# A change to a kernel

A Trainium2 kernel in raw Bass. Each change is traced through the code before it is run; then its result is given, and at the end why.

## The inputs

From the reference program:

~~~python
D_MODEL = 1024
BATCH = 1
SEQ = 512
DEPTH = 2
WINDOWS = (128, 512, 2048)
DILATIONS = (1, 4, 16)
N_GROUPS = 3
HEADS_PER_GROUP = 8
HEAD_DIM = 128
N_ATTN_HEADS = N_GROUPS * HEADS_PER_GROUP
ATTN_OUT_WIDTH = HEADS_PER_GROUP * HEAD_DIM
QKV_WIDTH = N_GROUPS * 3 * HEADS_PER_GROUP * HEAD_DIM
NUM_BUCKETS = 32
MAX_DISTANCE = 2048
LRU_WIDTH = D_MODEL
LRU_BLOCKS = 4
LRU_BLOCK_WIDTH = LRU_WIDTH // LRU_BLOCKS
LRU_CONV_WIDTH = 4
LRU_C = 8.0
D_FF = 3 * D_MODEL
FFN_CONV_WIDTH = 3
RMS_EPS = 1e-6
NEG_INF = -1e30
N_ATTN_LAYERS = (DEPTH + 1) // 2
N_LRU_LAYERS = DEPTH // 2
HEAD_DIM_2 = 64
Q_BLOCK = 128
ROPE_THETA = 10000.0
EPS = 1e-6
NSA_HEADS = 8
NSA_KV_GROUPS = 2
NSA_CMP_LEN = 32
NSA_CMP_STRIDE = 16
NSA_CMP_HIDDEN = 128
NSA_SEL_LEN = 64
NSA_SEL_TOPK = 16
NSA_WINDOW = 512
FORCE_SCORE = 1e9
NSA_WIDTH = NSA_HEADS * HEAD_DIM_2
NSA_KV_WIDTH = NSA_KV_GROUPS * HEAD_DIM_2
FOX_HEADS = 8
FOX_WIDTH = FOX_HEADS * HEAD_DIM_2
MEM_LEN = 256
MEM_HEADS = 4
N_BRANCH = 3
def setup_inputs(seed=0):
    out = dict(first_inputs(seed))
    for name, value in second_inputs(seed + 1).items():
        if name != "x":
            out[name + "_2"] = value
    return out
def setup_inputs(seed=0):
    import zlib
    import numpy as np
    out = dict(_drawn_inputs(seed))
    spreads = {}
    factors = {'lru_ga_b': 8.0,
     'lru_gx_b': 8.0,
     'mem_2': 2.729,
     'norm_g_2': 6.051,
     'mem_norm_g_2': 8.0,
     'nsa_q_norm_2': 8.0,
     'nsa_k_norm_2': 8.0,
     'cmp_pe_k_2': 8.0,
     'cmp_w1_k_2': 3.739,
     'cmp_w2_k_2': 3.663,
     'cmp_pe_v_2': 8.0,
     'fox_q_norm_2': 8.0,
     'fox_k_norm_2': 8.0,
     'mem_q_norm_2': 8.0,
     'mem_k_norm_2': 8.0}
    for name, (base, spread) in spreads.items():
        noise = np.random.default_rng([zlib.crc32(name.encode()), seed]).standard_normal(out[name].shape)
        drawn = base * np.exp(spread * noise) if base else spread * noise
        out[name] = __import__('jax').numpy.asarray(drawn.astype(out[name].dtype))
    for name, factor in factors.items():
        out[name] = (out[name] * factor).astype(out[name].dtype)
    return out
~~~

## The kernel

This version passes the check below. Parts that the changes do not touch are left out, as marked.

~~~python
from contextlib import ExitStack
import numpy as np
import concourse.bass as bass
from concourse import mybir
F32 = mybir.dt.float32
F32R = mybir.dt.float32r
BF16 = mybir.dt.bfloat16
I32 = mybir.dt.int32
ACT = mybir.ActivationFunctionType
ALU = mybir.AluOpType
AX_X = mybir.AxisListType.X
P = 128
T = 512
D = 1024
DC = D // P
TT = T // P
FC = 3 * D // P
NEG = -1.0e30
SLOTS = 3
# ... lines 20 to 24 left out
HD = 64
M = 256
MT = M // P
CMP_L, CMP_S = 32, 16
NC = T // CMP_S - 1
LAYER_COLS = 2 * DC + 9 + 2 * CMP_L + P + HD
C_NORM, C_MEMNORM, C_GAINS, C_PE, C_W2 = 0, DC, 2 * DC, 2 * DC + 9, 2 * DC + 9 + 2 * CMP_L
G_NSA_Q, G_CMP_K, G_SEL_K, G_WIN_K, G_FOX_Q, G_FOX_K, G_MEM_Q, G_MEM_K, G_FOX_BIAS = range(9)
# ... lines 33 to 38 stand in the diff
        self.sem, self.n, self.value, self.counted, self.engine = sem, 0, {}, False, None
    def on(self, instruction, key=None, by=1):
        instruction.then_inc(self.sem, by)
        if not self.counted:
            assert self.engine in (None, instruction.name), "events of one semaphore come from one engine"
            self.engine = instruction.name
        self.n += by
        self.value[key] = self.n
        return self.sem, self.n
    def __getitem__(self, key):
        return self.sem, self.value[key] if self.counted else 1
class Signals:
    def __init__(self, nc, ctx):
        self.every = []
        def new(name):
            self.every.append(Signal(ctx.enter_context(nc.semaphore(name))))
            return self.every[-1]
        self.unit_loaded = [new(f"unit_loaded_{s}") for s in range(SLOTS)]
        self.gains_loaded, self.ident_loaded = new("gains_loaded"), new("ident_loaded")
        self.x_loaded = [new(f"x_loaded_{k}") for k in range(DC // 2)]
        self.lru_loaded, self.taps_loaded = new("lru_cols_loaded"), new("taps_loaded")
        self.bias_loaded = [new(f"bias_loaded_{s}") for s in range(2)]
# ... lines 61 to 67 stand in the diff
        self.weighted, self.rows_turned = new("values_weighted"), new("rows_turned")
        self.rotated, self.compressed = new("rotated"), new("compressed")
        self.hi_done, self.squared = new("hi_done"), new("squared")
        self.wide_ready, self.bank_copied = new("factor_wide_ready"), new("bank_copied")
        self.exponentials, self.turned_out = new("exponentials_done"), new("turned_copied_out")
        self.rows_out, self.act_step = new("rows_copied_out"), new("function_applied")
# ... lines 74 to 76 left out
        self.evicted, self.residual_added = new("bank_evicted"), new("residual_added")
        self.squares_added, self.dve_step = new("squares_added"), new("vector_step_done")
        self.biased, self.maximum, self.normalized = new("logits_biased"), new("maximum_found"), new("rows_normalized")
        self.stored, self.roped = new("output_stored"), new("roped")
        self.prepared, self.gate_rows, self.short_turned_out = new("layer_prepared"), new("gate_rows_ready"), new("short_turned_copied_out")
# ... lines 82 to 92 left out
class Area:
    def __init__(self, nc, at):
        self.nc, self.at = nc, at
    def take(self, name, shape, dt=F32):
        size = 2 if dt == BF16 else 4
        for n in shape[1:]:
            size *= n
        step = 512 if size >= 512 else 32
        self.at = -(-self.at // step) * step
        t = self.nc.alloc_sbuf_tensor_at(name, shape, dt, offset=self.at)
        self.at += -(-size // 32) * 32
        return t
# ... lines 105 to 113 left out
    def __init__(self, name, src, gain, hi, lo, sq, r, n_tiles=TT, banks=(7, 6), heads=False):
        self.name, self.src, self.gain, self.hi, self.lo, self.sq, self.r = name, src, gain, hi, lo, sq, r
# ... lines 116 to 120 left out
class Core:
    def __init__(self, nc, ctx, t):
        self.nc, self.t, self.s = nc, t, Signals(nc, ctx)
        self.bank = [ctx.enter_context(nc.psum_tensor(f"bank{b}", [P, T], F32)) for b in range(8)]
        a = Area(nc, 1152)
        self.w_raw = [a.take(f"w_raw{s}", [P, D]) for s in range(SLOTS)]
        self.w_hi = [a.take(f"w_hi{s}", [P, D], F32R) for s in range(SLOTS)]
        self.w_lo = [a.take(f"w_lo{s}", [P, D], F32R) for s in range(SLOTS)]
# ... lines 129 to 139 left out
        self.hi, self.lo = a.take("in_hi", [P, DC, T], F32R), a.take("in_lo", [P, DC, T], F32R)
        self.y, self.acc = a.take("out_y", [P, DC, T]), a.take("out_squares", [P, T])
        self.sq = [a.take(f"square{j}", [P, T]) for j in range(2)]
# ... lines 143 to 166 left out
    def block_two(self, at):
# ... lines 168 to 177 left out
        self.w1 = flat[:, 0:CMP_L * P]
        self.xw = flat[:, CMP_L * P:CMP_L * (P + 2 * NC)].rearrange("p (l n) -> p l n", l=CMP_L)
# ... lines 180 to 189 stand in the diff
        self.mem_scale, self.mem_minus = a.take("mem_scale", [P, 4 * TT]), a.take("mem_minus", [P, 4 * TT])
        a.at = -(-a.at // 512) * 512
        late = a.at
        self.fb = a.take("fox_base_head", [P, 8, T], BF16)
# ... lines 194 to 200 stand in the diff
        ropes = a.at
        self.ep_rope = [a.take(f"ep_rope{j}", [P, T]) for j in range(2)]
        self.group_r = [a.take(f"group_r{j}", [P, 64]) for j in range(5)]
        self.group_m, self.group_a = a.take("group_m", [P, 64]), a.take("group_a", [P, 64])
# ... lines 205 to 215 stand in the diff
        a = Area(self.nc, 195072)
        self.ml, self.mh, self.mem = a.take("mem_lo", [P, DC, M], F32R), a.take("mem_hi", [P, DC, M], F32R), a.take("mem_in", [P, DC, M])
        a = Area(self.nc, 195072)
        self.z_sq = [a.take(f"z_square{j}", [P, T]) for j in range(DC)]
        a = Area(self.nc, 195072)
        self.fox_v, self.fox_k, self.fox_q = (a.take(n, [P, 4, T]) for n in ("fox_v", "fox_k", "fox_q"))
        a = Area(self.nc, 195072 + 2 * 4 * T * 4)
        fox_hi = a.take("fox_o_hi", [P, 4, T], F32R)
        a = Area(self.nc, -(-inner // 512) * 512)
        nsa_hi, mem_hi = a.take("nsa_o_hi", [P, 4, T], F32R), a.take("mem_o_hi", [P, 4, T], F32R)
        self.o_hi = [nsa_hi, fox_hi, mem_hi]
# ... lines 227 to 234 stand in the diff
        self.uh, self.ul = a.take("u_hi", [P, DC, T], F32R), a.take("u_lo", [P, DC, T], F32R)
        assert a.at <= 195072, a.at
    def gain(self, kind, layer):
# ... lines 238 to 255 left out
    for layer in range(2):
# ... lines 257 to 261 left out
    for layer in range(2):
# ... lines 263 to 268 left out
def pe_unit(pe, c, key, jobs):
    assert c.order[c.u] == key, (c.order[c.u], key)
    hi, lo = c.w_hi[c.u % SLOTS], c.w_lo[c.u % SLOTS]
    pe.wait_ge(*c.s.unit_split[c.u])
    for out, tiles, start, stop in jobs:
        for n, (tile, rh, rl) in enumerate(tiles):
# ... lines 275 to 277 left out
            last = pe.matmul(out, lo[:, w], rh, start=False, stop=stop and n == len(tiles) - 1)
# ... lines 279 to 283 left out
def pe_project(pe, c, key, out, hi, lo, k0=0, start=True, stop=True):
    pe_unit(pe, c, key, [(out, [(k, hi[:, k0 + k, :], lo[:, k0 + k, :]) for k in range(DC)], start, stop)])
def pe_together(pe, c, keys, outs, hi, lo, ready):
    first = c.u
    assert c.order[first:first + len(keys)] == keys
    for k in range(DC):
# ... lines 290 to 292 left out
        for u, out in enumerate(outs):
            if k == 0:
                pe.wait_ge(*c.s.unit_split[first + u])
# ... lines 296 to 298 left out
            last = pe.matmul(out, wl[:, w], hi[:, k, :], start=False, stop=k == DC - 1)
# ... lines 300 to 326 left out
def pe_post_begin(pe, c, name):
# ... lines 328 to 330 left out
    pe.wait_ge(*c.s.factor_found["post", name])
    pe_spread(pe, c, c.bank[6], c.narrow[0], TT, ("post", name))
def act_norm_chunk(act, c, z, k):
    c.s.hi_done.on(act.activation(z.hi[:, k, :], z.src[:, k, :], ACT.Copy, scale=z.gain[:, k:k + 1]), (z.name, k))
    if k >= len(z.sq):
        act.wait_ge(*c.s.tokens_summed[z.name, k - len(z.sq)])
# ... lines 337 to 344 left out
def dve_rsqrt(dve, c, r, ss, tmp, scale, factor=None):
    m, a = tmp
    step = c.s.dve_step
# ... lines 348 to 357 left out
    for turn in range(3):
# ... lines 359 to 363 left out
        last = dve.scalar_tensor_tensor(r, a, 1.5, r, ALU.add, ALU.mult)
        if turn < 2 or factor is not None:
            d = step.on(last)
    if factor is not None:
        dve.wait_ge(*d)
        last = dve.tensor_tensor(r, r, factor[0], ALU.mult)
# ... lines 370 to 382 left out
def dve_post_begin(dve, c, name, gain):
    dve.wait_ge(*c.s.tokens_summed["post", name])
    r, m, a = [b[:, 0:TT] for b in c.narrow]
    c.s.factor_found.on(dve_rsqrt(dve, c, r, c.bank[7][:, 0:TT], (m, a), 1.0 / D), ("post", name))
    dve.wait_ge(*c.s.factor_spread["post", name])
    dve_post_scale(dve, c, name, gain, 0)
def dve_post_scale(dve, c, name, gain, k):
    c.s.dve_step.on(dve.scalar_tensor_tensor(c.sq[k % 2][:, :], c.y[:, k, :], gain[:, k:k + 1], c.bank[6][:, :], ALU.mult, ALU.mult), (name, k))
# ... lines 391 to 400 stand in the diff
        act_norm_chunk(act, c, z, k)
    act_norm_wide(act, c, z)
def dve_norm_start(dve, c, z, post=None, gain=None):
    if post:
# ... lines 405 to 414 left out
def pe_out(pe, c, name, keys, hi, lo, banks, pieces=1, ready=None, begun=0):
# ... lines 416 to 422 left out
def act_out(act, c, name, keys, banks, pieces=1):
    for n in range(DC):
        b = c.bank[banks[n % len(banks)]]
        act.wait_ge(*c.s.unit_multiplied[keys[n * pieces + pieces - 1]])
# ... lines 427 to 460 left out
def pe_values_one(pe, c, a, r):
# ... lines 462 to 464 left out
    if r == 0 and a:
        pe.wait_ge(*c.s.stored["attn", a - 1])
    rows = [c.v[s][0][:, j, :] for j in range(TT)] + [c.v[s][1][:, r, :], c.v[s][2][:, r, :]]
# ... lines 468 to 528 left out
def act_attention_one(act, c, z):
    for h in range(HEADS):
# ... lines 531 to 534 left out
        for j in range(9):
            if h == 0 and j == 0:
                act_norm_start(act, c, z, lambda k: c.s.x_loaded[k // 2]["all"])
            if h == HEADS - 1 and j == 0:
                act.wait_ge(*c.s.prepared["decay"])
# ... lines 540 to 560 left out
def dve_softmax_one(dve, c, a, r):
    w, st, bias = c.logit[r % 2], c.stat[r % 2], c.bias[a % 2]
    dve.wait_ge(*c.s.logits_ready[a, r])
# ... lines 564 to 567 left out
    dve_step = c.s.dve_step
# ... lines 569 to 592 left out
        for j, (kind, g) in enumerate(KINDS):
# ... lines 594 to 627 left out
    c.s.act_step.on(act.activation(e, e, ACT.Exp, scale=-1.0), name)
def dve_log_sigmoid(dve, c, out, v, w, name, key):
    e, z2, p = w
    step = c.s.dve_step
    dve.wait_ge(*c.s.act_step[name])
# ... lines 633 to 659 left out
def dve_decay(dve, c):
# ... lines 661 to 664 left out
    dve.wait_ge(*c.s.dve_step["decay"])
    c.s.prepared.on(dve.tensor_scalar(c.rate[:, :], c.rate[:, :], 8.0, None, ALU.mult), "rate")
def pe_ffn(pe, c, layer, z, post):
    pe_post_begin(pe, c, post)
    pe_norm_start(pe, c, z, [("up", layer, 0, 0), ("up", layer, 0, 1), ("up", layer, 1, 0)])
    for n in range(FC):
        for half in range(2):
            if 2 * n + half < 3:
                continue
            if n >= 3:
                pe.wait_ge(*c.s.evicted["up", layer, n - 3, half])
            pe_project(pe, c, ("up", layer, n, half), c.bank[2 * (n % 3) + half][:, :], z.hi, z.lo)
    def ready(q):
# ... lines 678 to 684 stand in the diff
            w = c.taps[:, 8 * FC * layer + 8 * n + 4 * half:8 * FC * layer + 8 * n + 4 * half + 4]
            act.wait_ge(*c.s.evicted["up", layer, n, half])
# ... lines 687 to 689 left out
        act.wait_ge(*c.s.dve_step["conv", layer, n, 0])
        c.s.act_step.on(act.activation(c.cg[s][:, :], c.cg[s][:, :], ACT.Gelu_apprx_tanh), ("gelu", layer, n))
        act.wait_ge(*c.s.dve_step["gated", layer, n])
# ... lines 693 to 699 left out
def dve_ffn(dve, c, layer, z, post, post_gain):
    dve_norm_start(dve, c, z, post, post_gain)
    d = None
    for n in range(FC):
        s = n % 3 % 2
        for half, buf in ((0, c.cg[s]), (1, c.cv[s])):
            raw = c.raw[half]
            w = c.taps[:, 8 * FC * layer + 8 * n + 4 * half:8 * FC * layer + 8 * n + 4 * half + 4]
            dve.wait_ge(*c.s.unit_multiplied["up", layer, n, half])
            if n:
                dve.wait_ge(*c.s.dve_step["conv", layer, n - 1, half])
            c.s.evicted.on(dve.tensor_tensor(raw[:, :], c.bank[2 * (n % 3) + half][:, :], z.wide, ALU.mult), ("up", layer, n, half))
            dve.wait_ge(*c.s.act_step["conv", layer, n, half])
# ... lines 713 to 715 left out
        dve.wait_ge(*c.s.act_step["gelu", layer, n])
        dve.wait_ge(*c.s.dve_step["conv", layer, n, 1])
# ... lines 718 to 725 left out
def pe_lru(pe, c, z, post):
    pe_post_begin(pe, c, post)
    pe_norm_start(pe, c, z, [("lru_in", n) for n in range(3)])
    for n in range(3, DC):
        pe.wait_ge(*c.s.evicted["lru_in", n - 3])
        pe_project(pe, c, ("lru_in", n), c.bank[n % 3][:, :], z.hi, z.lo)
    for b in range(4):
        banks = [c.bank[4 * ((b + 1) % 2) + q] for q in range(4)]
        pe.wait_ge(*c.s.lo_done["lru", 2 * b + 1, "conv"])
        if b == 1:
            pe.wait_ge(*c.s.evicted["lru_in", DC - 1])
        if b >= 2:
            pe.wait_ge(*c.s.act_step["gate", b - 2])
        pe_unit(pe, c, ("lru_gates", b), [(banks[q][:, :], [(2 * q + k, c.sh[:, 2 * b + k, :], c.sl[:, 2 * b + k, :]) for k in range(2)], True, True)
                                          for q in range(4)])
    pe.wait_ge(*c.s.act_step["gate", 3])
# ... lines 742 to 747 left out
    pe_out(pe, c, "lru_out", [("lru_out", n) for n in range(DC)], c.sh, c.sl, (0, 1, 2, 3), begun=2)
def act_lru_parts(act, c, n):
# ... lines 750 to 756 stand in the diff
        c.s.act_step.on(act.activation(c.xb[:, n, :], c.lru_raw[n % 2][:, :], ACT.Identity, scale=w[:, 3:4], bias=w[:, 4:5]), ("conv", n))
        if n >= 1:
# ... lines 759 to 777 left out
    for ch in range(DC):
        act.wait_ge(*c.s.dve_step["root", ch])
# ... lines 780 to 783 left out
    for ch in range(DC):
        act.wait_ge(*c.s.dve_step["gated", ch])
# ... lines 786 to 793 left out
def dve_lru(dve, c, z, post, post_gain):
    dve_norm_start(dve, c, z, post, post_gain)
    step = c.s.dve_step
    for n in range(DC):
        raw, w = c.lru_raw[n % 2], c.lru[:, 8 * n:8 * n + 8]
        dve.wait_ge(*c.s.unit_multiplied["lru_in", n])
        if n >= 2:
            dve.wait_ge(*step["conv", n - 2, 3])
        c.s.evicted.on(dve.tensor_tensor(raw[:, :], c.bank[n % 3][:, :], z.wide, ALU.mult), ("lru_in", n))
        if n >= 1:
            dve_lru_parts(dve, c, n - 1)
        dve.wait_ge(*c.s.act_step["conv", n])
# ... lines 806 to 811 left out
    for ch in range(DC):
        dve.wait_ge(*c.s.act_step["gate_x", ch])
        step.on(dve.tensor_tensor(c.gx[:, ch, :], c.gx[:, ch, :], c.xb[:, ch, :], ALU.mult), ("gated_x", ch))
    for ch in range(DC):
        dve.wait_ge(*c.s.act_step["decay", ch])
# ... lines 817 to 823 left out
    for ch in range(DC):
        if ch < DC // 2:
            dve_lru_gb(dve, c, z, ch)
        dve.wait_ge(*c.s.act_step["sqrt", ch])
# ... lines 828 to 832 left out
    for ch in range(DC):
        dve.wait_ge(*c.s.act_step["gelu", ch])
# ... lines 835 to 840 left out
    def __init__(self, m, kind, dst, gain=None, heads=2, memory=False):
        self.m, self.kind, self.dst, self.gain, self.heads, self.memory = m, kind, dst, gain, heads, memory
        self.n = M if memory else T
        self.tiles = self.n // P
        self.turn, self.group, self.at = 0, None, None
class Group:
    def __init__(self, c, which, every, col):
        self.of = [every[m] for m in which]
        self.heads, self.tiles, self.memory = self.of[0].heads, self.of[0].tiles, self.of[0].memory
        self.w, self.last, self.col = self.heads * self.tiles, which[-1], col
        self.cols = self.w * len(which)
        self.r = c.group_r[col // 64][:, 0:self.cols]
        for i, s in enumerate(self.of):
# ... lines 854 to 860 stand in the diff
        for m in (2 * n, 2 * n + 1):
# ... lines 862 to 882 left out
    if s and s.kind in ("q", "k"):
# ... lines 884 to 900 left out
def pe_projections(pe, c, layer):
    z, zm = c.layer_norm(layer), c.memory_norm(layer)
    every, groups = slots(c)
    compressed, memory = pe_compressed(pe, c, layer), pe_memory(pe, c, zm)
    c.free = {b: None for b in range(8)}
    pe_norm_start(pe, c, z, [("z", layer, m) for m in range(3)])
    for m in range(SLOTS_TWO + 1):
        if m < SLOTS_TWO:
            s = every[m]
            if m >= 3:
# ... lines 911 to 914 left out
                hi, lo = (zm.hi, zm.lo) if s.memory else (z.hi, z.lo)
# ... lines 916 to 923 left out
def pe_later(pe, c, layer, what, s):
    if what == "sums":
        pe.wait_ge(*c.s.squared["ep", layer, s.m])
# ... lines 927 to 934 left out
    elif what == "spread":
        pe.wait_ge(*(c.s.widened[layer, s.m] if s.heads == 2 else c.s.factor_found["ep", layer, s.group.last]))
# ... lines 937 to 942 left out
    elif what == "rope":
        pe.wait_ge(*(c.s.stored["ep", layer, s.m] if s.kind == "k" else c.s.bank_copied["z", layer, s.m] if s.kind == "q" else c.s.evicted["z", layer, s.m]))
# ... lines 945 to 954 left out
    elif what == "gates":
        pe.wait_ge(*c.s.act_step["gates", layer])
# ... lines 957 to 961 left out
def act_projections(act, c, layer):
    z, zm = c.layer_norm(layer), c.memory_norm(layer)
    every, groups = slots(c)
# ... lines 965 to 971 stand in the diff
    for m in range(SLOTS_TWO + 1):
# ... lines 973 to 987 left out
def act_widen(act, c, layer, s):
    act.wait_ge(*c.s.factor_found["ep", layer, s.group.last])
    if s.m >= 25:
        act.wait_ge(*c.s.factor_spread["ep", layer, s.m - 2])
    r = s.group.r[:, s.at:s.at + s.group.w]
    c.s.widened.on(act.activation(c.ep_wide[s.m % 2][:, :].rearrange("p (h d) -> p h d", d=HD), r.unsqueeze(2).to_broadcast([P, 2 * s.tiles, HD]), ACT.Copy), (layer, s.m))
def act_epilogue(act, c, layer, s, every):
    bank = c.bank[s.m % 4]
    if s.kind in ("q", "k"):
        act.wait_ge(*c.s.unit_multiplied["z", layer, s.m])
        gain = c.cols[:, layer, C_GAINS + s.gain:C_GAINS + s.gain + 1]
        c.s.bank_copied.on(act.activation(s.dst, bank[:, 0:s.n], ACT.Copy, scale=gain), ("z", layer, s.m))
        if s.turn >= 2:
            act.wait_ge(*c.s.tokens_summed["ep", layer, two_turns_back(every, s).m])
# ... lines 1002 to 1007 left out
def dve_projections(dve, c, layer):
    z, zm = c.layer_norm(layer), c.memory_norm(layer)
    every, groups = slots(c)
    compressed, memory, forget = dve_compressed(dve, c, layer), dve_memory(dve, c, layer, zm), dve_forget(dve, c, layer)
# ... lines 1012 to 1041 left out
def dve_epilogue(dve, c, layer, s, every, z):
    bank = c.bank[s.m % 4]
    if s.kind in ("q", "k"):
        return
    dve.wait_ge(*c.s.unit_multiplied["z", layer, s.m])
    if s.kind == "rows":
        if s.turn >= 2:
            dve.wait_ge(*c.s.rows_turned[layer, two_turns_back(every, s).m])
        last = dve.tensor_tensor(c.ep_vt[s.turn % 2][:, 0:s.n], bank[:, 0:s.n], z.wide, ALU.mult)
    elif s.kind == "gates":
        dve.tensor_tensor(c.gs[0:32, :], bank[0:32, :], z.wide[0:32, :], ALU.mult)
        last = dve.tensor_tensor(c.fr[F_ROW:P, :], bank[F_ROW:P, :], z.wide[F_ROW:P, :], ALU.mult)
    else:
        last = dve.tensor_tensor(s.dst, bank[:, :], z.wide, ALU.mult)
    c.s.evicted.on(last, ("z", layer, s.m))
def dve_later(dve, c, layer, what, s, z):
    if what == "factors":
        dve_group_factors(dve, c, layer, s, z)
    elif what == "spread":
        dve.wait_ge(*c.s.factor_spread["ep", layer, s.m])
        dve.wait_ge(*c.s.bank_copied["z", layer, s.m])
        c.s.stored.on(dve.tensor_tensor(s.dst, s.dst, c.bank[6][:, 0:s.n], ALU.mult), ("ep", layer, s.m))
    elif what == "rope":
        dve.wait_ge(*c.s.rotated[layer, s.m])
        if s.m:
            dve.wait_ge(*c.s.roped[layer, 0 if s.m == 3 else s.m - 1])
# ... lines 1068 to 1074 stand in the diff
def dve_group_factors(dve, c, layer, g, z):
    step, count = c.s.dve_step, len(g.of)
    dve.wait_ge(*c.s.tokens_summed["ep", layer, g.last])
    dve.wait_ge(*c.s.prepared[z.name])
# ... lines 1079 to 1097 left out
    d = c.s.factor_found.on(dve.tensor_tensor(split(r), split(r), f, ALU.mult), ("ep", layer, g.last))
# ... lines 1099 to 1120 left out
    _, layer = z.name
# ... lines 1122 to 1143 left out
def pe_compress(pe, c, layer, which):
    yield
    b = c.bank[5]
    pe.wait_ge(*c.s.prepared["xw", layer, which])
# ... lines 1148 to 1153 left out
def pe_compressed(pe, c, layer):
    cb, w2 = c.bank[5], c.cols[:, layer, C_W2:C_W2 + P + HD]
    yield from pe_compress(pe, c, layer, 0)
    pe.wait_ge(*c.s.act_step["cmp", layer, 0])
# ... lines 1158 to 1160 left out
    pe.wait_ge(*c.s.squared["cmp", layer])
# ... lines 1162 to 1165 left out
    pe.wait_ge(*c.s.prepared["cmp_wide", layer])
# ... lines 1167 to 1170 left out
    pe.wait_ge(*c.s.act_step["cmp", layer, 1])
# ... lines 1172 to 1175 left out
def act_compress(act, c, layer, which):
    yield
    act.wait_ge(*c.s.compressed[layer, which])
    if which:
        act.wait_ge(*c.s.compressed[layer, "keys"])
    c.s.act_step.on(act.activation(c.hid[:, :], c.bank[5][:, 0:2 * NC], ACT.Silu), ("cmp", layer, which))
    yield
def act_compressed(act, c, layer):
    cb = c.bank[5]
    yield from act_compress(act, c, layer, 0)
    act.wait_ge(*c.s.compressed[layer, 0])
    c.s.w1_loaded.on(act.dma_start(c.w1, c.t["cmp_w1"][2 * layer + 1]), (layer, 1), 16)
# ... lines 1188 to 1194 stand in the diff
    yield
    yield from act_compress(act, c, layer, 1)
    act.wait_ge(*c.s.compressed[layer, "values"])
    c.s.bank_copied.on(act.activation(c.cmp_v[:, :], cb[0:NC, 0:P], ACT.Copy), ("cmp", layer))
def dve_compress(dve, c, layer, which):
# ... lines 1200 to 1203 left out
    else:
        dve.wait_ge(*c.s.roped[layer, 0])
        dve.wait_ge(*c.s.dve_step["blank", layer])
    for g in range(2):
        rows = slice(g * HD, (g + 1) * HD)
# ... lines 1209 to 1215 left out
def dve_compressed(dve, c, layer):
    yield from dve_compress(dve, c, layer, 0)
    yield
    dve.wait_ge(*c.s.tokens_summed["cmp", layer])
# ... lines 1220 to 1222 left out
    c.s.prepared.on(dve.tensor_copy(c.cmp_wide[:, :].rearrange("p (h d) -> p h d", d=HD), nar[0].unsqueeze(2).to_broadcast([NC, 2, HD])), ("cmp_wide", layer))
    yield
# ... lines 1225 to 1231 stand in the diff
    lo, hi, top = slice(F_ROW, P), slice(F_ROW + 32, P), slice(F_ROW, F_ROW + 32)
    raw, rest, acc = c.fr, w[1], w[2]
# ... lines 1234 to 1266 left out
        d = step.on(dve.tensor_scalar(c.fb[:, h, :], c.fox_base[:, :], k[:, K_SEL + h:K_SEL + h + 1], None, ALU.mult), ("fox_base", layer, h))
        yield
# ... lines 1269 to 1275 stand in the diff
        self.index = self.t = None
def tasks_of(layer):
# ... lines 1278 to 1283 left out
            for pair in zip(tile(n, a), tile(n, b)):
                out += pair
# ... lines 1286 to 1293 stand in the diff
TAIL_MERGE = {144: (0, 1), 145: (1, 2), 146: (2, 0), 147: (3, 3), 148: (4, 4)}
STEPS = TASKS + 12
# ... lines 1296 to 1304 left out
def pe_attend(pe, c, layer):
    z, tasks = c.layer_norm(layer), tasks_of(layer)
    pe.wait_ge(*c.s.roped[layer, 8])
    pe.wait_ge(*c.s.stored["cmp", layer])
    for now in range(STEPS):
        if now < TASKS:
            pe_logits(pe, c, tasks[now])
        if 0 <= now - 2 < TASKS:
            pe_turn(pe, c, tasks[now - 2])
        if 0 <= now - 4 < TASKS:
            pe_output(pe, c, tasks[now - 4])
# ... lines 1316 to 1322 stand in the diff
            j, b = TAIL_MERGE[now]
# ... lines 1324 to 1340 stand in the diff
    pe.wait_ge(*c.s.stored["rows", layer, n, j])
    pe_free(pe, c, b)
    for i in range(TT):
        m = pe.matmul(c.bank[b][:, i * P:i * P + P], c.o_rows[n % 2][j][:, i, :], c.ident[:, :], is_transpose=True)
# ... lines 1345 to 1367 stand in the diff
    u = 3 + t.index % 2
    b, p = c.bank[u], c.at_p[t.index % 3]
# ... lines 1370 to 1375 left out
def pe_output(pe, c, t):
    u = 5 + t.index % 2
    o, pt, values = c.bank[u][:, 0:t.width], c.at_pt[t.index % 3], values_of(c, t)
    if t.index == 0:
        pe.wait_ge(*c.s.bank_copied["cmp", t.layer])
# ... lines 1381 to 1388 left out
def act_attend(act, c, layer):
    tasks = tasks_of(layer)
    for now in range(STEPS):
# ... lines 1392 to 1397 left out
        if now < TASKS:
# ... lines 1399 to 1401 left out
            if t.index >= 3:
                act.wait_ge(*c.s.turned[t.t - 3])
# ... lines 1404 to 1415 stand in the diff
        s = c.o_all[:, n + 4 * j, :]
        c.s.act_step.on(act.activation(s, s, ACT.Silu), ("silu", layer, n, j))
# ... lines 1418 to 1427 left out
def dve_attend(dve, c, layer):
# ... lines 1429 to 1434 stand in the diff
        if now < TASKS:
            t = tasks[now]
            st = c.at_st[t.index % 6]
            dve.wait_ge(*c.s.logits_ready[t.t])
            if t.t >= 6:
                dve.wait_ge(*c.s.stored[t.t - 6])
# ... lines 1441 to 1470 left out
def dve_back(dve, c, layer, n, j, b):
    o = c.o_all[:, n + 4 * j, :]
    dve.wait_ge(*c.s.rows_turned["back", layer, n, j])
    dve.wait_ge(*c.s.act_step["silu", layer, n, j])
# ... lines 1475 to 1478 left out
def dve_store(dve, c, t):
    st, o = c.at_st[t.index % 6], c.bank[5 + t.index % 2][:, 0:t.width]
    kind = {"fox": 1, "mem": 2}.get(t.kind, 0)
# ... lines 1482 to 1484 left out
    dve.wait_ge(*c.s.dve_step["factor", t.t])
    if t.n >= 2 and t.kind in ("cmp", "fox", "mem"):
        dve.wait_ge(*c.s.rows_turned["back", t.layer, t.n - 2, kind])
    if t.kind in ("sel", "win"):
        dve.wait_ge(*c.s.stored[t.t - 2])
# ... lines 1490 to 1499 left out
def pe_merge(pe, c, layer):
# ... lines 1501 to 1521 left out
    for n in range(2, DC):
        b = W_OUT_BANKS[n % 4]
        if n >= 4:
            pe.wait_ge(*c.s.residual_added["w_out", layer, n - 4])
# ... lines 1526 to 1528 left out
def act_merge(act, c, layer):
    for i in range(4):
# ... lines 1531 to 1533 left out
        for e in range(2):
            act.wait_ge(*c.s.dve_step["sum", layer, i, e])
            c.s.hi_done.on(act.activation(c.uh[:, 2 * i + e, :], c.g[3 * e][:, :], ACT.Copy), ("merge", layer, i, e))
    if layer == 0:
# ... lines 1538 to 1540 left out
        for k in range(DC):
            act.wait_ge(*c.s.residual_added["w_out", 0, k])
            act_norm_chunk(act, c, z, k)
    else:
        for k in range(1, DC, 2):
            act.wait_ge(*c.s.residual_added["w_out", 1, k])
            c.s.out_stored.on(act.dma_start(c.t["out"][:, (k - 1) * T:(k + 1) * T], c.x[:, k - 1:k + 1, :].rearrange("p a b -> p (a b)")), k, 16)
        act.wait_ge(*c.s.out_stored[DC - 1])
def dve_merge(dve, c, layer):
    z, g, step = c.layer_norm(layer), [b[:, :] for b in c.g], c.s.dve_step
    for i in range(4):
        for j in range(6):
            dve.wait_ge(*c.s.unit_multiplied["merge", layer, i, j])
            if i:
                dve.wait_ge(*(c.s.lo_done["merge", layer, i - 1, j // 3] if j % 3 == 0 else step["add", layer, i - 1, j]))
            c.s.evicted.on(dve.tensor_tensor(g[j], c.bank[j][:, :], z.wide, ALU.mult), ("merge", layer, i, j))
        for br in range(3):
            for e in range(2):
                j = 3 * e + br
                dve.wait_ge(*c.s.unit_multiplied["branch", layer, i, br])
                dve.wait_ge(*c.s.act_step["merge", layer, i, j])
# ... lines 1562 to 1564 left out
                    d = step.on(dve.tensor_tensor(g[3 * e], g[3 * e], g[j], ALU.add), ("add", layer, i, j))
# ... lines 1566 to 1577 left out
def pe_program(pe, c):
# ... lines 1579 to 1587 left out
    pe.wait_ge(*c.s.prepared["masks"])
    for layer in range(2):
# ... lines 1590 to 1608 left out
    for layer in range(2):
# ... lines 1610 to 1612 left out
def dve_program(dve, c):
# ... lines 1614 to 1621 left out
    dve_ffn(dve, c, 1, norms["ffn1"], "lru_out", c.gain(1, 1))
    for layer in range(2):
        dve_projections(dve, c, layer)
# ... lines 1625 to 1630 stand in the diff
        if u >= SLOTS:
            pool.wait_ge(*c.s.unit_multiplied[u - SLOTS])
        d = c.s.unit_hi.on(pool.tensor_scalar(c.w_hi[s][:, :], c.w_raw[s][:, :], 1.0, 0.0, ALU.mult, ALU.add))
        pool.wait_ge(*d)
        for quarter in range(4):
# ... lines 1636 to 1641 stand in the diff
        if u >= SLOTS:
            sp.wait_ge(*c.s.unit_split[u - SLOTS])
# ... lines 1644 to 1647 left out
        c.order = unit_order()
# ... lines 1649 to 1660 left out
def _bias_rows(rel_bias):
    u = np.arange(P)
    out = np.empty((HEADS, P, DIL * T + 2 * P), np.float32)
    def put(lo, m, valid, dil, g):
        rows = rel_bias[_bucket(np.clip(m, 0, P) * dil)]
# ... lines 1666 to 1682 left out
def _layout_one(i):
    f = {k: np.asarray(v) for k, v in i.items()}
    qkv = _units(f["attn_w_qkv"][0]).reshape(GROUPS, 3, HEADS, P, D)
    order = [(2, 0), (2, 1), (2, 2), (0, 0), (1, 0), (0, 1), (1, 1), (0, 2), (1, 2)]
    parts = [qkv[g, kind, h][None] for h in range(HEADS) for kind, g in order]
    parts.append(_units(f["attn_w_o"][0]))
    def ffn(layer):
        up = _units(f["ffn_w_up"][layer])
# ... lines 1691 to 1701 left out
    for layer in range(2):
# ... lines 1703 to 1712 left out
def _layout_two(i):
# ... lines 1714 to 1717 left out
    for layer in range(2):
        w = f["w_in"][layer]
        kv = _units(w[:, 512:1280])
        fr = np.concatenate([w[:, 3352:3360]] * 3 + [zero], axis=1)
# ... lines 1722 to 1764 left out
    sel = np.stack([inside & (p % 8 == h) for h in range(8)], axis=1)
# ... lines 1766 to 1786 left out
~~~

## The check

Each version is built for the chip and then run in the instruction-level simulator with its race detector on. The run must end, and the outputs must be finite and agree with the reference within bounds. A version can fail by a data race, a semaphore race, a deadlock, NaN or inf, wrong values, a read of memory that it has not written, or a refusal by the build. The simulator fills memory that was never written with NaN and refuses most reads of bytes that still belong to an earlier tile.

## Change 1, to the kernel above

~~~diff
--- before.py
+++ after.py
@@ -33,6 +33,7 @@
 K_COS, K_SIN, K_ROT, K_MASK, K_CMASK, K_HALF, K_SEL, K_PART = 0, T, 2 * T, 2 * T + P, 2 * T + 2 * P, 2 * T + 3 * P, 2 * T + 3 * P + 2, 2 * T + 3 * P + 10
 CONST_COLS = K_PART + 3
 F_ROW = 64
+FREE = 195072 - 2048
 N_COLS = 8 * 8
 class Signal:
     def __init__(self, sem):
@@ -61,7 +62,7 @@
         self.consts_loaded = new("consts_loaded")
         self.w1_loaded, self.mem_loaded = new("cmp_w1_loaded"), new("mem_loaded")
         self.out_stored = new("out_stored")
-        self.unit_hi, self.unit_split = new("unit_hi_done"), new("unit_split")
+        self.unit_hi, self.unit_split, self.post_added = new("unit_hi_done"), new("unit_split"), new("post_added")
         self.unit_multiplied = new("unit_multiplied")
         self.tokens_summed, self.factor_spread = new("tokens_summed"), new("factor_spread")
         self.logits_ready, self.turned = new("logits_ready"), new("turned")
@@ -180,10 +181,12 @@
         inner = a.at
         self.nsa_q, self.mem_q = a.take("nsa_q", [P, 4, T]), a.take("mem_q", [P, 4, T])
         merged = a.at
-        self.sel_k, self.win_k = a.take("sel_k", [P, T]), a.take("win_k", [P, T])
+        self.sel_k, self.win_k = ([a.take(f"{n}{j}", [P, T]) for j in range(2)] for n in ("sel_k", "win_k"))
         self.sel_v, self.win_v = a.take("sel_v", [P, TT, P]), a.take("win_v", [P, TT, P])
         self.mem_k, self.mem_v = a.take("mem_k", [P, 4, M]), a.take("mem_v", [P, MT, T])
-        self.cmp_k, self.cmp_v = a.take("cmp_k", [P, NC]), a.take("cmp_v", [NC, P])
+        self.cmp_k = [a.take(f"cmp_k{j}", [P, NC]) for j in range(2)]
+        self.at_st = [a.take(f"at_st{j}", [P, 6]) for j in range(6)]
+        self.cmp_v = a.take("cmp_v", [NC, P])
         self.gate = a.take("gate_rows", [P, TT, 32])
         self.fox_base, self.fox_rhs = a.take("fox_base", [P, T], BF16), a.take("fox_rhs", [P, T], BF16)
         self.nsa_scale, self.nsa_minus = a.take("nsa_scale", [P, 8 * TT]), a.take("nsa_minus", [P, 8 * TT])
@@ -194,7 +197,8 @@
         work = a.at
         a = Area(self.nc, late)
         self.kc = [a.take(n, [P, T]) for n in ("cmp_src_k", "cmp_src_v")]
-        self.gs, self.fr = a.take("gate_cols", [P, T]), a.take("forget", [P, T])
+        self.gs = self.fr = a.take("gate_cols_and_forget", [P, T])
+        self.mem_sq = [a.take(f"mem_square{j}", [P, M]) for j in range(2)]
         assert a.at == work
         self.ep_sq = [a.take(f"ep_sq{j}", [P, T]) for j in range(2)]
         self.ep_vt = [a.take(f"ep_vt{j}", [P, T]) for j in range(2)]
@@ -205,11 +209,10 @@
         self.fw = [a.take(f"forget_work{j}", [P, T]) for j in range(3)]
         a.at = -(-a.at // 512) * 512
         self.ep_wide = [Area(self.nc, a.at).take("ep_wide0", [P, T]), Area(self.nc, ropes).take("ep_wide1", [P, T])]
-        self.mem_sq = [a.take(f"mem_square{j}", [P, M]) for j in range(2)]
         self.mem_r = Factor(a, "mem_factor", MT, heads=True)
         self.hid = a.take("cmp_hidden", [P, 2 * NC])
         self.parts = [a.take(f"fox_part{j}", [P, T], BF16) for j in range(3)]
-        self.cmp_sq = a.take("cmp_squares", [P, NC])
+        self.cmp_raw, self.cmp_sq = a.take("cmp_raw", [P, NC]), a.take("cmp_squares", [P, NC])
         self.cmp_nar = [a.take(f"cmp_nar{j}", [NC, 2]) for j in range(3)]
         self.cmp_wide = a.take("cmp_wide", [NC, P])
         assert a.at <= 195072, a.at
@@ -227,8 +230,9 @@
         a = Area(self.nc, work)
         self.at_p = [a.take(f"at_p{j}", [P, T]) for j in range(3)]
         self.at_pt = [a.take(f"at_pt{j}", [P, T]) for j in range(3)]
-        self.at_st = [a.take(f"at_st{j}", [P, 6]) for j in range(6)]
         self.o_rows = [[a.take(f"o_rows{s}{j}", [P, TT, P]) for j in range(3)] for s in range(2)]
+        assert a.at <= FREE, a.at
+        self.fq = [Area(self.nc, at - 2048).take("fox_q_first", [P, T]), a.take("fox_q_second", [P, T])]
         assert a.at <= 195072, a.at
         a = Area(self.nc, merged)
         self.g = [a.take(f"merge_g{j}", [P, T]) for j in range(6)]
@@ -391,10 +395,12 @@
 def dve_post_chunk(dve, c, name, gain, k):
     if k + 1 < DC:
         if k >= 1:
-            dve.wait_ge(*c.s.residual_added[name, k - 1])
+            dve.wait_ge(*c.s.post_added[name, k - 1])
         dve_post_scale(dve, c, name, gain, k + 1)
-    dve.wait_ge(*c.s.dve_step[name, k])
-    c.s.residual_added.on(dve.tensor_tensor(c.x[:, k, :], c.x[:, k, :], c.sq[k % 2][:, :], ALU.add), (name, k))
+def pool_post(pool, c, name):
+    for k in range(DC):
+        pool.wait_ge(*c.s.dve_step[name, k])
+        c.s.post_added.on(pool.tensor_tensor(c.x[:, k, :], c.x[:, k, :], c.sq[k % 2][:, :], ALU.add), (name, k))
 def act_norm_start(act, c, z, came):
     for k in range(DC):
         act.wait_ge(*came(k))
@@ -678,7 +684,7 @@
         return c.s.lo_done["hid", layer, FC - 1 if q == 2 else FC - 7] if q in (0, 2) else None
     pe_out(pe, c, ("down", layer), [("down", layer, n, q) for n in range(DC) for q in range(3)], c.hid_hi, c.hid_lo, (6, 7), 3, ready)
 def act_ffn(act, c, layer, z, post):
-    act_norm_start(act, c, z, lambda k: c.s.residual_added[post, k])
+    act_norm_start(act, c, z, lambda k: c.s.post_added[post, k])
     for n in range(FC):
         s = n % 3 % 2
         for half, buf in ((0, c.cg[s]), (1, c.cv[s])):
@@ -750,7 +756,7 @@
     act.wait_ge(*c.s.dve_step["conv", n, 3])
     c.s.hi_done.on(act.activation(c.sh[:, n, :], c.xb[:, n, :], ACT.Copy), ("lru", n, "conv"))
 def act_lru(act, c, z, post):
-    act_norm_start(act, c, z, lambda k: c.s.residual_added[post, k])
+    act_norm_start(act, c, z, lambda k: c.s.post_added[post, k])
     for n in range(DC):
         w = c.lru[:, 8 * n:8 * n + 8]
         act.wait_ge(*c.s.evicted["lru_in", n])
@@ -854,7 +860,7 @@
             s.group, s.at = self, i * self.w
 def slots(c):
     out = [("key", c.kc[0][:, :]), ("value", c.kc[1][:, :]), ("gates", None)]
-    out += [("k", c.sel_k[:, :], G_SEL_K), ("k", c.win_k[:, :], G_WIN_K)]
+    out += [("k", c.sel_k[0][:, :], G_SEL_K), ("k", c.win_k[0][:, :], G_WIN_K)]
     out += [("q", c.nsa_q[:, n, :], G_NSA_Q) for n in range(4)]
     out += [("rows", c.sel_v[:, :, :]), ("rows", c.win_v[:, :, :])]
     for n in range(4):
@@ -965,7 +971,7 @@
     compressed, memory = act_compressed(act, c, layer), act_memory(act, c, zm)
     if layer == 0:
         for k in range(DC):
-            act.wait_ge(*c.s.residual_added[("down", 1), k])
+            act.wait_ge(*c.s.post_added[("down", 1), k])
             act_norm_chunk(act, c, z, k)
         c.s.w1_loaded.on(act.dma_start(c.w1, c.t["cmp_w1"][0]), (0, 0), 16)
     act_norm_wide(act, c, z)
@@ -1068,7 +1074,14 @@
         c.s.dve_step.on(dve.tensor_tensor(c.ep_rope[0][:, :], s.dst, c.kk[:, K_COS:K_COS + T], ALU.mult))
         d = c.s.dve_step.on(dve.tensor_tensor(c.ep_rope[1][:, :], c.bank[5][:, :], c.kk[:, K_SIN:K_SIN + T], ALU.mult), ("rot", layer, s.m))
         dve.wait_ge(*d)
-        c.s.roped.on(dve.tensor_tensor(s.dst, c.ep_rope[0][:, :], c.ep_rope[1][:, :], ALU.add), (layer, s.m))
+        if s.kind == "k":
+            first, second = (c.sel_k, c.win_k)[s.m - 3]
+            dve.memset(second[0:HD, :], 0.0)
+            dve.memset(first[HD:P, :], 0.0)
+            dve.tensor_tensor(second[HD:P, :], c.ep_rope[0][HD:P, :], c.ep_rope[1][HD:P, :], ALU.add)
+            c.s.roped.on(dve.tensor_tensor(first[0:HD, :], c.ep_rope[0][0:HD, :], c.ep_rope[1][0:HD, :], ALU.add), (layer, s.m))
+        else:
+            c.s.roped.on(dve.tensor_tensor(s.dst, c.ep_rope[0][:, :], c.ep_rope[1][:, :], ALU.add), (layer, s.m))
     elif what == "gates":
         dve.wait_ge(*c.s.rows_turned[layer, s.m])
         c.s.gate_rows.on(dve.tensor_copy(c.gate[:, :, :], c.bank[4][:, 0:TT * 32].rearrange("p (t n) -> p t n", n=32)), layer)
@@ -1188,7 +1201,7 @@
     act.wait_ge(*c.s.compressed[layer, "keys"])
     for g in range(2):
         rows = slice(g * HD, (g + 1) * HD)
-        act.activation(c.cmp_k[rows, :], cb[rows, g * NC:(g + 1) * NC], ACT.Copy)
+        act.activation(c.cmp_raw[rows, :], cb[rows, g * NC:(g + 1) * NC], ACT.Copy)
         m = act.activation(c.cmp_sq[rows, :], cb[rows, g * NC:(g + 1) * NC], ACT.Square)
     c.s.squared.on(m, ("cmp", layer))
     yield
@@ -1225,7 +1238,11 @@
     dve.wait_ge(*c.s.factor_spread["cmp", layer])
     dve.wait_ge(*c.s.squared["cmp", layer])
     gain = c.cols[:, layer, C_GAINS + G_CMP_K:C_GAINS + G_CMP_K + 1]
-    c.s.stored.on(dve.scalar_tensor_tensor(c.cmp_k[:, :], c.cmp_k[:, :], gain, c.bank[6][:, 0:NC], ALU.mult, ALU.mult), ("cmp", layer))
+    for g in range(2):
+        rows = slice(g * HD, (g + 1) * HD)
+        dve.memset(c.cmp_k[1 - g][rows, :], 0.0)
+        d = dve.scalar_tensor_tensor(c.cmp_k[g][rows, :], c.cmp_raw[rows, :], gain[rows, :], c.bank[6][rows, 0:NC], ALU.mult, ALU.mult)
+    c.s.stored.on(d, ("cmp", layer))
     yield from dve_compress(dve, c, layer, 1)
 def dve_forget(dve, c, layer):
     k, w, parts, step = c.kk, c.fw, c.parts, c.s.dve_step
@@ -1269,7 +1286,7 @@
 class Task:
     def __init__(self, layer, n, i, j, kind):
         self.layer, self.n, self.i, self.j, self.kind = layer, n, i, j, kind
-        self.q, self.h = slice(i * P, i * P + P), slice(j * HD, (j + 1) * HD)
+        self.q = slice(i * P, i * P + P)
         self.keys, self.width = {"cmp": NC, "mem": M}.get(kind, (i + 1) * P), P if kind == "mem" else HD
         self.which = {"cmp": 0, "sel": 1, "win": 2}.get(kind)
         self.rows, self.tiles = min(self.keys, P), (self.keys + P - 1) // P
@@ -1286,8 +1303,8 @@
     for index, t in enumerate(out):
         t.index, t.t = index, layer * len(out) + index
     return out
-CHUNK, TASKS = 36, 144
-GATE_STEPS = {s: (0, s - 10) for s in range(10, 18)} | {s: (1, s - 19) for s in range(19, 27)} | {s: (2, s - 28) for s in range(28, 36)}
+CHUNK, TASKS, STAGE = 36, 144, 5
+GATE_STEPS = {10: (0, 0), 14: (0, 4), 19: (1, 0), 23: (1, 4), 28: (2, 0), 32: (2, 4)}
 GATE_OUT = {18: (0, 0), 27: (0, 1), 0: (1, 2)}
 BACK = {5: 0, 7: 1, 9: 2}
 BACK_HI, BACK_LO = {6: 0, 8: 1, 10: 2}, {7: 0, 9: 1, 11: 2}
@@ -1316,7 +1333,7 @@
         n, step = divmod(now, CHUNK)
         if n < 4 and step in GATE_STEPS:
             u, k = GATE_STEPS[step]
-            pe_silu_tile(pe, c, layer, z, 3 * n + u, k)
+            pe_silu_half(pe, c, layer, z, 3 * n + u, k)
         if n and step in BACK:
             pe_back(pe, c, layer, n - 1, BACK[step], 6 if now == TASKS + 7 else 7)
         if now in TAIL_MERGE:
@@ -1324,17 +1341,19 @@
             pe_merge_unit(pe, c, layer, z, 0, j)
         if now == TASKS + 7:
             pe_merge_unit(pe, c, layer, z, 0, 5)
-def pe_silu_tile(pe, c, layer, z, u, k):
+def pe_silu_half(pe, c, layer, z, u, first):
     key = ("silu", layer, u)
     assert c.order[c.u] == key
-    if k == 0:
+    if first == 0:
         pe.wait_ge(*c.s.unit_split[c.u])
         pe_free(pe, c, 7)
-    hi, lo, w, out = c.w_hi[c.u % SLOTS], c.w_lo[c.u % SLOTS], slice(k * P, k * P + P), c.bank[7][:, :]
-    pe.matmul(out, hi[:, w], z.hi[:, k, :], start=k == 0, stop=False)
-    pe.matmul(out, hi[:, w], z.lo[:, k, :], start=False, stop=False)
-    last = pe.matmul(out, lo[:, w], z.hi[:, k, :], start=False, stop=k == DC - 1)
-    if k == DC - 1:
+    hi, lo, out = c.w_hi[c.u % SLOTS], c.w_lo[c.u % SLOTS], c.bank[7][:, :]
+    for k in range(first, first + DC // 2):
+        w = slice(k * P, k * P + P)
+        pe.matmul(out, hi[:, w], z.hi[:, k, :], start=k == 0, stop=False)
+        pe.matmul(out, hi[:, w], z.lo[:, k, :], start=False, stop=False)
+        last = pe.matmul(out, lo[:, w], z.hi[:, k, :], start=False, stop=k == DC - 1)
+    if first:
         pe_unit_done(c, key, last)
         c.free[7] = c.s.evicted["silu", layer, u]
 def pe_back(pe, c, layer, n, j, b):
@@ -1345,23 +1364,24 @@
     c.s.rows_turned.on(m, ("back", layer, n, j))
     c.free[b] = c.s.gated["back", layer, n, j]
 def pe_logits(pe, c, t):
-    b, q, i, j, h, last = c.bank[t.index % 3], t.q, t.i, t.j, t.h, slice(t.i * P, (t.i + 1) * P)
+    b, q, i, j, last = c.bank[t.index % 3], t.q, t.i, t.j, slice(t.i * P, (t.i + 1) * P)
     pe_free(pe, c, t.index % 3)
     c.free[t.index % 3] = c.s.exponentials[t.t]
     if t.kind == "cmp":
-        pe.matmul(b[:, 0:NC], c.nsa_q[h, t.n, q], c.cmp_k[h, :], start=True, stop=False)
+        pe.matmul(b[:, 0:NC], c.nsa_q[:, t.n, q], c.cmp_k[j][:, :], start=True, stop=False)
         m = pe.matmul(b[:, 0:NC], c.identb[:, :], c.maskb[:, P + 32 * i:P + 32 * i + NC], start=False, stop=True)
     elif t.kind == "mem":
         m = pe.matmul(b[:, 0:M], c.mem_q[:, t.n, q], c.mem_k[:, t.n, :], start=True, stop=True)
     elif t.kind == "fox":
         pe.wait_ge(*c.s.stored["ep", t.layer, 24 + 2 * t.n])
         pe.wait_ge(*c.s.dve_step["fox_base", t.layer, 2 * t.n + j])
-        pe.matmul(b[:, 0:t.keys], c.fox_q[h, t.n, q], c.fox_k[h, t.n, 0:t.keys], start=True, stop=False)
+        pe.wait_ge(*c.s.act_step["staged", t.layer, t.n])
+        pe.matmul(b[:, 0:t.keys], c.fq[j][:, q], c.fox_k[:, t.n, 0:t.keys], start=True, stop=False)
         pe.matmul(b[:, 0:t.keys], c.fb[:, 2 * t.n + j, q], c.fox_rhs[:, 0:t.keys], start=False, stop=False)
         m = pe.matmul(b[:, last], c.identb[:, :], c.maskb[:, 0:P], start=False, stop=True)
     else:
-        k = c.sel_k if t.kind == "sel" else c.win_k
-        pe.matmul(b[:, 0:t.keys], c.nsa_q[h, t.n, q], k[h, 0:t.keys], start=True, stop=False)
+        k = (c.sel_k if t.kind == "sel" else c.win_k)[j]
+        pe.matmul(b[:, 0:t.keys], c.nsa_q[:, t.n, q], k[:, 0:t.keys], start=True, stop=False)
         m = pe.matmul(b[:, last], c.identb[:, :], c.maskb[:, 0:P], start=False, stop=True)
     c.s.logits_ready.on(m, t.t)
 def pe_turn(pe, c, t):
@@ -1404,12 +1424,24 @@
             c.s.exponentials.on(act.activation(c.at_p[t.index % 3][:, 0:t.keys], c.bank[t.index % 3][:, 0:t.keys], ACT.Exp,
                                                scale=exp_scale(c, t), bias=st[:, 1:2], accum_out=st[:, 2:3]), t.t)
         n, step = divmod(now, CHUNK)
+        if n < 4 and step == STAGE:
+            act_stage(act, c, layer, n, tasks)
         if n and step == 3:
             act_silu(act, c, layer, n - 1)
         if n and step in BACK_HI:
             j = BACK_HI[step]
             act.wait_ge(*c.s.gated["back", layer, n - 1, j])
             c.s.hi_done.on(act.activation(c.o_hi[j][:, n - 1, :], c.o_all[:, n - 1 + 4 * j, :], ACT.Copy), ("back", layer, n - 1, j))
+def act_stage(act, c, layer, n, tasks):
+    if n:
+        act.wait_ge(*c.s.logits_ready[tasks[CHUNK * n - 3].t])
+    else:
+        act.wait_ge(*c.s.prepared["fox_blank", layer])
+    act.wait_ge(*c.s.stored["ep", layer, 23 + 2 * n])
+    for j in range(2):
+        h = slice(j * HD, (j + 1) * HD)
+        d = act.activation(c.fq[j][h, :], c.fox_q[h, n, :], ACT.Copy)
+    c.s.act_step.on(d, ("staged", layer, n))
 def act_silu(act, c, layer, n):
     for j in range(3):
         act.wait_ge(*c.s.evicted["silu", layer, 3 * n + j])
@@ -1429,6 +1461,8 @@
     z, step, tasks = c.layer_norm(layer), c.s.dve_step, tasks_of(layer)
     dve.wait_ge(*step["nsa_scale", layer])
     dve.wait_ge(*step["mem_scale", layer])
+    dve.memset(c.fq[0][HD:P, :], 0.0)
+    c.s.prepared.on(dve.memset(c.fq[1][0:HD, :], 0.0), ("fox_blank", layer))
     for now in range(STEPS):
         if 0 <= now - 5 < TASKS:
             dve_store(dve, c, tasks[now - 5])
@@ -1625,6 +1659,8 @@
         dve_attend(dve, c, layer)
         dve_merge(dve, c, layer)
 def pool_program(pool, c):
+    begins = {("up", 0, 0, 0): "attn_out", ("lru_in", 0): ("down", 0), ("up", 1, 0, 0): "lru_out", ("z", 0, 0): ("down", 1)}
+    post = {c.order.index(key) + SLOTS - 1: name for key, name in begins.items()}
     for u in range(len(c.order)):
         s = u % SLOTS
         pool.wait_ge(*c.s.unit_loaded[s][u])
@@ -1636,6 +1672,8 @@
             w = slice(quarter * D // 4, (quarter + 1) * D // 4)
             last = pool.tensor_tensor(c.w_lo[s][:, w], c.w_raw[s][:, w], c.w_hi[s][:, w].bitcast(F32), ALU.subtract)
         c.s.unit_split.on(last, u)
+        if u in post:
+            pool_post(pool, c, post[u])
 def sp_program(sp, c):
     for u in range(len(c.order)):
         s = u % SLOTS
~~~

### Trace

1. Hunks in order.
- `FREE = 195072 - 2048` is a constant. A semaphore `post_added` is new.
- `sel_k`, `win_k` and `cmp_k` become pairs. `at_st` moves ahead of `late`.
- `gs` and `fr` become one tile, and `mem_sq` moves behind it. `cmp_raw` is new.
- `fq` is a pair: one tile at `at - 2048`, one after `o_rows`.
- The residual add moves from DVE to Pool (`pool_post`); the ACT waits follow it.
- `slots` passes `sel_k[0]` and `win_k[0]`. Rope of a `k` slot writes two padded tiles. `cmp_k` is written as two padded tiles.
- Gate units run in halves. Logits use 128 rows. `act_stage` and two memsets fill `fq`.
- `pool_program` calls `pool_post` after four chosen units.

2. Pool placement. `post` maps `c.order.index(key) + SLOTS - 1`, so for `("up", 0, 0, 0)` at index u0 Pool enters the post after splitting u0+2. Could PE need a unit that Pool has not split? `pe_norm_start` takes exactly three units in the ffn, the lru and the projections: u0, u0+1, u0+2. All are split. Splitting u0+2 needs `unit_multiplied[u0-1]`, which belongs to the previous phase. `pe_post_begin` uses no unit. The fourth unit waits behind eight adds that depend on DVE and on nothing Pool still owes. No cycle.

3. Buffers of the post. k=0: DVE scales chunk 1 into `sq[1]`; no wait is needed. k=1: it waits `post_added[name, 0]`, then writes `sq[0]`. k=6: it waits for add 5, then writes `sq[1]`. k=7 scales nothing. Pool waits `dve_step[name, k]` for each k, including chunk 0 from `dve_post_begin`. Keys agree: "attn_out", ("down", 0), "lru_out" and ("down", 1) are the names that `act_ffn`, `act_lru` and `act_projections` wait on. Pool's operands are SBUF, legal for GpSimd. Only Pool increments `post_added`, so the one-engine assertion holds. The next ACT writer of `sq` follows all eight waits in `act_norm_start`.

4. Loaded `x`: does Pool read it ordered after the DMA? ACT waits `x_loaded` in `act_norm_start`; PE follows ACT, DVE follows PE, and Pool waits on DVE. Ordered through the chain.

5. Late area: `kc` 4096 + shared tile 2048 + two `mem_sq` of 1024 = 8192 bytes. `fb` is 8*512*2 = 8192. `assert a.at == work` holds. The shared tile is written in rows 0:32 as gates and rows 64:128 as forget; the forget slices start at `F_ROW`. The printed rows are disjoint. `mem_sq` lies under heads 6 and 7 of `fb`. The memory factor has to consume the squares before memory slots; the exact generator order is left out.

6. Scratch. From `work`: `ep_sq` and `ep_vt` 8192, ropes 4096, `group_r` 1280, `group_m` and `group_a` 512, padding to 14336, `fw` to 20480. `ep_wide0` stands at 20480 through a separate `Area`, so it does not advance `a`. Before, its 2048 bytes lay on the two `mem_sq`; now they lie on `mem_r` and `hid`, up to the front of `parts`. Can these be live together?
`act_widen` writes it for even m. The printed `s.m >= 25` guard fits uses at 4 and then 24 to 30. The late uses wait `factor_found` of their own group, after memory slots on DVE. The m=4 use depends on where the memory, compress and forget generators stand, and those loop bodies are left out. This stays open, as a possible race rather than a shown one.

7. Rope for m=3. `dve.wait_ge(*d)` covers both products, since one cumulative DVE semaphore counts them. Only then is `first[HD:P]` cleared, after `s.dst` has been read; PE's read is covered by `rotated`. `second` gets zero in rows 0:64 and the sum in 64:128; `first` the reverse. All four quarters are written. The increment sits on the last instruction; the Trainium skill's PSUM page states that VectorE's queue is strict FIFO. PE waits `roped[layer, 8]`, later than 3 and 4. Inputs of each add both start at partition 64 or both at 0, so the two-quadrant hazard is absent.

8. `cmp_k`. g=0 clears `cmp_k[1][0:64]` and writes `cmp_k[0][0:64]`; g=1 clears `cmp_k[0][64:128]` and writes `cmp_k[1][64:128]`. `cmp_raw` is written by ACT for both halves before `squared`, which DVE waits on. One PSUM input per instruction, as the skill's PSUM page requires. `stored["cmp"]` follows the last write.

9. Logits. With j=1, `nsa_q[:, n, q]` holds both heads, and `k[1]` is zero in rows 0:64, so only head 1 contributes. Every row of both operands is written, so zero never meets unwritten NaN. Fox does the same with `fq[j]` against whole `fox_k`. Values unchanged.

10. `fq`. DVE clears `fq[0][64:128]` and `fq[1][0:64]`; ACT copies the complementary halves after `prepared["fox_blank", layer]`. For n=1 ACT waits `logits_ready` of task 33 before overwriting. Whether the last fox task is at or before 33, and whether the first fox task comes after index 5, lies in left-out `tasks_of` lines. If a fox task came at index 5 or earlier, PE would wait for a stage that ACT had not reached. Not shown either way. `fq[1]` sits at `work` + 24576, over the end of the compression scratch, such as `cmp_wide`, whose PE reader DVE has waited out by `factor_spread["cmp", layer]`. What lies at `at - 2048` is defined in left-out lines.

11. Gate halves. `GATE_STEPS` 10/14, 19/23, 28/32 run chunks 0-3 and 4-7. `start=k == 0` falls only in the first half and `stop` only at k=7. Bank 7 is used by `pe_back` at steps 5, 7 and 9, outside every open group. `GATE_OUT` evicts at 18, 27 and 0, after each unit ends.

12. Other overlays. `at_st` takes six slots of 32 bytes in the region later covered by merge buffers. DVE finishes its stores before `dve_merge`, and ACT writes `uh` only after `sum`. `o_rows` now starts at offset 12288, on `group_r`; its first write follows an exponential that ACT issued after every widen. Asserts guard both ends of the area; the total cannot be formed without `at`.

13. Weighing. No printed line yields a certain fault. Two places rest on unseen order: `ep_wide0` over `mem_r` and `hid`, which would show as a data race, and the stage at step 5, which would show as a deadlock. The riskiest shown access is PE's read of `fq[j]`, closed by `pe.wait_ge(*c.s.act_step["staged", t.layer, t.n])` with `fox_blank` behind it. The forecast is a pass with moderate doubt; a race on `ep_wide0` is the nearest alternative.

Verdict before the run: it passes the check (chance of passing: 56 in 100).

### Result

The version read memory that it had not written, or went out of bounds.

~~~text
RuntimeError: Attempt to read data for sbuf tensor mem_factor_square1_199 (id: 156) accessed memory that's potentially conflicting with
  - ep_wide0_194 (line 103, 
~~~

## Trying a fix

Step 6 found it: the message, cut after "line 103", names `mem_factor_square1_199` (id 156) as read and `ep_wide0_194` as conflicting, the overlay on `mem_r`. One repair takes bytes outside the scratch; reserving 2048 there likely exceeds 195072, while `at - 2048` already serves `fq[0]` later.

~~~diff
--- before.py
+++ after.py
@@ -209,5 +209,5 @@
         self.fw = [a.take(f"forget_work{j}", [P, T]) for j in range(3)]
         a.at = -(-a.at // 512) * 512
-        self.ep_wide = [Area(self.nc, a.at).take("ep_wide0", [P, T]), Area(self.nc, ropes).take("ep_wide1", [P, T])]
+        self.ep_wide = [Area(self.nc, at - 2048).take("ep_wide0", [P, T]), Area(self.nc, ropes).take("ep_wide1", [P, T])]
         self.mem_r = Factor(a, "mem_factor", MT, heads=True)
         self.hid = a.take("cmp_hidden", [P, 2 * NC])
~~~

`ep_wide0` leaves `mem_r` and `hid`, and no space total grows. It shares bytes only with `fq[0]` inside this block, whose memset follows the DVE waits on the spreads. The new risk is the left-out tile ending at `at`: if the projections still use it, another conflict appears. The attention stage has also not been reached by the first run, so a deadlock or a race may still be hidden there. A pass is somewhat more likely than not. Chance of passing: 60 in 100.

The patched version passed the check.

The run confirms that moving `ep_wide0` to `at - 2048` clears the refused read; the patched version was not run on a chip. The patch cures the fault and adds no wait. It gives up a separate place: `ep_wide0` and `fq[0]` now share 2048 bytes. What else lies at `at - 2048` is defined in left-out lines, so that place rests on the passing run and not on printed code. That a reservation would likely exceed 195072 was a guess at left-out lines, untested, as was "not been reached by the first run": the message does not show how far the other engines were.

## Why change 1 failed

The deciding rule is the checker's: most reads of bytes that another tile has since overwritten are refused, even where waits order the accesses. Tiles may share bytes when their accesses are ordered and each, once the other has been written, is not read until it is written again. Before the change, `Area(self.nc, a.at).take("ep_wide0", [P, T])` left `a.at` unmoved, and the two `mem_sq` taken next, 1024 bytes each, filled exactly its 2048 bytes. They kept `mem_r` clear of it.

On a chip (not run) the overlay is physical: in that order the memory factor would come from widened factors, so wrong values.

The trace in hindsight. Step 6 reached the place and its arithmetic is right: 14336 + 6144 = 20480. It then stopped at "a possible race rather than a shown one", and step 13 turned that into a pass. Nothing printed ordered the factor's use before the m = 4 widening, so the lost reservation deserved to decide the forecast. The printed sign was the exact fit of two `mem_sq` behind an `Area` that leaves `a.at` unmoved.

Step 6 also claimed that the overlay reached `hid` and "the front of `parts`"; the size of `Factor` is not printed, so only its start is shown. Step 10's example of `cmp_wide` under `fq[1]` rests on the same unprinted size. Step 13 expected a data race, while the checker reported a read of conflicting memory.

The second suspicion, the stage at step 5, is untouched by the repair and stands in the patched version, which did not deadlock in the simulator.

To carry over. When a buffer is moved out of an area, look for a tile placed at the same offset through a separate `Area` that does not advance the cursor; the moved buffer may have been its only reservation, and the next tile taken inherits the overlap.
